# A change to a kernel

A Trainium2 kernel in Tile. Each change is traced through the code before it is run; then its result is given, and at the end why.

## The inputs

From the reference program:

~~~python
D_MODEL = 2048
BATCH = 1
SEQ = 256
DEPTH = 2
CHUNK = 64
Q_BLOCK = 128
N_MIXERS = 2
CONV_WIDTH = 31
N_HEADS = 16
QK_NOPE_DIM = 128
QK_ROPE_DIM = 64
V_HEAD_DIM = 128
Q_LORA_RANK = 512
KV_LORA_RANK = 512
D_FF = 4 * D_MODEL
ROPE_THETA = 10000.0
NORM_EPS = 1e-6
LN_EPS = 1e-5
N_CONV_LAYERS = (DEPTH + 1) // 2
N_MLA_LAYERS = DEPTH // 2
kernel_name = "hybrid_conformer_conv_mla_sqrelu_trunk"
_drawn_inputs = setup_inputs
def setup_inputs(seed: int = 0) -> dict:
    key = jax.random.key(seed)
    ks = iter(jax.random.split(key, 32))
    f32 = jnp.float32
    def dense(shape, fan_in):
        return jax.random.normal(next(ks), shape, f32) * (fan_in ** -0.5)
    def gain(shape):
        return 1.0 + 0.02 * jax.random.normal(next(ks), shape, f32)
    def bias(shape):
        return 0.02 * jax.random.normal(next(ks), shape, f32)
    Nc, Nm, D = N_CONV_LAYERS, N_MLA_LAYERS, D_MODEL
    x = jax.random.normal(next(ks), (BATCH, SEQ, D), f32)
    positions = jnp.broadcast_to(jnp.arange(SEQ, dtype=jnp.int32)[None, :], (BATCH, SEQ))
    return {
        "x": x,
        "positions": positions,
        "norm_mixer_g": gain((DEPTH, D)),
        "norm_mlp_g": gain((DEPTH, D)),
        "conv_w_pw1": dense((Nc, D, 2 * D), D),
        "conv_b_pw1": bias((Nc, 2 * D)),
        "conv_w_dw": dense((Nc, CONV_WIDTH, D), CONV_WIDTH),
        "conv_b_dw": bias((Nc, D)),
        "conv_ln_g": gain((Nc, D)),
        "conv_ln_b": bias((Nc, D)),
        "conv_w_pw2": dense((Nc, D, D), D),
        "conv_b_pw2": bias((Nc, D)),
        "mla_w_in": dense((Nm, D, Q_LORA_RANK + KV_LORA_RANK + QK_ROPE_DIM), D),
        "mla_q_norm_g": gain((Nm, Q_LORA_RANK)),
        "mla_kv_norm_g": gain((Nm, KV_LORA_RANK)),
        "mla_w_q_up": dense((Nm, Q_LORA_RANK, N_HEADS * (QK_NOPE_DIM + QK_ROPE_DIM)), Q_LORA_RANK),
        "mla_w_kv_up": dense((Nm, KV_LORA_RANK, N_HEADS * (QK_NOPE_DIM + V_HEAD_DIM)), KV_LORA_RANK),
        "mla_w_o": dense((Nm, N_HEADS * V_HEAD_DIM, D), N_HEADS * V_HEAD_DIM),
        "mlp_w1": dense((DEPTH, D, D_FF), D),
        "mlp_w2": dense((DEPTH, D_FF, D), D_FF),
        "final_norm_g": gain((D,)),
    }
def setup_inputs(seed=0):
    import zlib
    import numpy as np
    out = dict(_drawn_inputs(seed))
    spreads = {}
    factors = {'norm_mixer_g': 4.019,
     'conv_b_pw1': 4.105,
     'conv_ln_g': 3.94,
     'conv_ln_b': 4.626,
     'conv_b_pw2': 2.671,
     'mla_q_norm_g': 8.0,
     'mla_kv_norm_g': 8.0,
     'final_norm_g': 2.905}
    for name, (base, spread) in spreads.items():
        noise = np.random.default_rng([zlib.crc32(name.encode()), seed]).standard_normal(out[name].shape)
        drawn = base * np.exp(spread * noise) if base else spread * noise
        out[name] = __import__('jax').numpy.asarray(drawn.astype(out[name].dtype))
    for name, factor in factors.items():
        out[name] = (out[name] * factor).astype(out[name].dtype)
    return out
~~~

## The kernel

This version passes the check below. Parts that the changes do not touch are left out, as marked.

~~~python
import math
from contextlib import ExitStack
from fractions import Fraction
import concourse.bass as bass
import concourse.tile as tile
from concourse import mybir
from concourse._compat import with_exitstack
from concourse.masks import make_identity
F32 = mybir.dt.float32
F32R = mybir.dt.float32r
BF16 = mybir.dt.bfloat16
I32 = mybir.dt.int32
# ... lines 13 to 15 left out
P = 128
D = 2048
KC = D // P
T = 2
S = T * P
FF = 4 * D
NB = 512
NNB = D // NB
W = 31
PAD = W - 1
H = 16
DN = 128
# ... lines 28 to 32 left out
PARTS = 4
PAD_CONST = 24
PAD_VECS = 16
PAD_SMALL = 8
PAD_RIGHT = 40
PAD_XT = 16
PAD_ASIDE = 16
PAD_KV = 48
PAD_STATS = 48
PAD_O = 16
WB = 6
LOOK = WB // 2 - 1
LAST_PE = 18
BUT_ONE_PE = 8
SIDE = 2
LAST_SIDE = (3, 6, 6)
JOIN = 14
LEAD = 7
# ... lines 51 to 60 stand in the diff
EPS = 1e-6
LN_EPS = 1e-5
SCALE = (DN + DR) ** -0.5
NEG = -1.0e30
TWO_PI = 2.0 * math.pi
def two_pi_parts(n, bits=6):
    rest = Fraction("6.283185307179586476925286766559005768394338798750")
    parts, lsb = [], Fraction(1, 8)
    for _ in range(n):
        q = (rest // lsb) * lsb
        parts.append(float(q))
        rest -= q
        lsb /= 1 << bits
    return parts
PI_PARTS = two_pi_parts(9)
@with_exitstack
def trunk_kernel(
# ... lines 78 to 97 left out
    mlp_w1: bass.AP,
    mlp_w2: bass.AP,
# ... lines 100 to 102 left out
):
# ... lines 104 to 107 left out
    wpool = ctx.enter_context(tc.tile_pool(name="wpool", bufs=2))
    small = ctx.enter_context(tc.tile_pool(name="small", bufs=1))
    psum, psum_cx = {}, [ExitStack()]
    def repool(name, **banks):
        psum_cx[0].close()
        psum_cx[0] = ExitStack()
        psum.clear()
        for kind, n in banks.items():
            psum[kind] = psum_cx[0].enter_context(tc.tile_pool(name=kind + name, bufs=n, space=PSUM, reuse_waits="tile"))
# ... lines 117 to 123 left out
    def nm(s):
        uid[0] += 1
        return f"{s}_{uid[0]}"
    def acc_tile():
        return psum["acc"].tile([P, NB], F32, tag="acc", name=nm("acc"))
    def tr_tile():
        return psum["tr"].tile([P, NB], F32, tag="tr", name=nm("tr")) if "tr" in psum else acc_tile()
    def load(srcs, nj, pool=None):
        shape = [P, nj, sum(src.shape[-1] for src in srcs)]
        if pool is None:
            raw = wpool.tile(shape, F32, tag="raw", name=nm("raw"), bufs=3)
        else:
            raw = pool.tile(shape, F32, tag="more", name=nm("raw"), bufs=1)
        at = 0
        for src in srcs:
            nc.sync.dma_start(raw[:, :, at : at + src.shape[-1]], src)
            at += src.shape[-1]
        return raw
    def split_half(raw, h, eng):
        _, nj, cols = raw.shape
# ... lines 144 to 146 left out
        nc.scalar.activation(hi, raw[:, js, :], AF.Copy)
        eng.tensor_tensor(lo, raw[:, js, :], hi.bitcast(F32), op=ALU.subtract)
        return hi, lo
    def split(raw, eng):
        half = raw.shape[1] // 2
        parts = [split_half(raw, h, eng) for h in range(2)]
# ... lines 153 to 158 left out
    def rows(w, k0, nk, c0, n):
        return w[k0 * P : (k0 + nk) * P, c0 : c0 + n].rearrange(
            "(j p) n -> p j n", p=P
        )
# ... lines 163 to 166 left out
    def hi_part(ps, hi, scale=1.0):
        nc.scalar.activation(hi, ps, AF.Copy, scale=scale)
    def lo_part(ps, hi, lo, scale=None):
        if scale is None:
# ... lines 171 to 175 left out
    def rsqrt(ms, n, eps, name):
# ... lines 177 to 179 left out
        nc.vector.tensor_scalar(v, ms, scalar1=eps, scalar2=None, op0=ALU.add)
# ... lines 181 to 184 left out
        nc.vector.scalar_tensor_tensor(out=y, in0=t, scalar=1.5, in1=y, op0=ALU.add, op1=ALU.mult)
# ... lines 186 to 189 left out
    def keep_warm(src, n):
        pt = acc_tile()
        for i in range(n):
            nc.tensor.transpose(pt[:, i % 4 * P : (i % 4 + 1) * P], src, ident)
    def rms_rstd(ssq, n_parts, dim, name):
        ms = small.tile([P, T], F32, tag=f"ms{name}", name=nm("ms"))
        if n_parts > 1:
            nc.vector.tensor_reduce(ms, ssq, axis=AX.X, op=ALU.add)
# ... lines 198 to 201 left out
    def to_T(src, k0, hi, lo, gain, pt=None):
        pt = pt if pt is not None else tr_tile()
        for j in range(2):
            for t in range(T):
                nc.tensor.transpose(
                    pt[:, j * S + t * P : j * S + (t + 1) * P],
                    src[:, t, (k0 + j) * P : (k0 + j + 1) * P],
# ... lines 209 to 216 left out
    xs = main.tile([P, T, D], F32, name="xs")
    for h in range(2):
        for t in range(T):
            (nc.sync, nc.scalar)[t].dma_start(
                xs[:, t, h * (D // 2) : (h + 1) * (D // 2)],
                x[0, t * P : (t + 1) * P, h * (D // 2) : (h + 1) * (D // 2)],
# ... lines 223 to 229 left out
        at = 0
# ... lines 231 to 238 left out
        at = 0
# ... lines 240 to 242 left out
    n_vecs, n_vecs2 = (sum(r for _, r in v) for v in (vec_rows, vec_rows2))
# ... lines 244 to 249 left out
    def right_pool(name, bufs):
        xt_cx[0].close()
        xt_cx[0] = ExitStack()
        return xt_cx[0].enter_context(tc.tile_pool(name=name, bufs=bufs, side="right", reuse_waits="tile"))
    ctx.callback(lambda: xt_cx[0].close())
    def open_xt(name, pad=0):
        pool = right_pool(name, 1)
        xt[:] = [
            pool.tile([P, KC // NNB, 2 * S], F32R, name=nm("xt")) for _ in range(NNB)
# ... lines 259 to 261 left out
    xh = lambda k: xt[k // 4][:, k % 4, :S]
# ... lines 263 to 265 left out
    xh_kt = lambda k, t: xh(k)[:, t * P : (t + 1) * P]
    xl_kt = lambda k, t: xl(k)[:, t * P : (t + 1) * P]
    def residual_stage(last, gain, r_scale=None):
        ssq = small.tile([P, T, NNB], F32, tag="ssq", name=nm("ssq"), bufs=2) if last else None
        def add(n, ps, t):
            sl = slice(n * NB, (n + 1) * NB)
            if r_scale is None:
                nc.vector.tensor_tensor(xs[:, t, sl], ps[t], xs[:, t, sl], op=ALU.add)
            else:
                nc.vector.scalar_tensor_tensor(
                    out=xs[:, t, sl], in0=ps[t], scalar=r_scale[:, t : t + 1], in1=xs[:, t, sl],
                    op0=ALU.mult, op1=ALU.add,
                )
        def prepare(n, only=None):
            sl = slice(n * NB, (n + 1) * NB)
            if last:
                if gain is not None:
                    for j in range(2):
                        to_T(xs, 4 * n + 2 * j, xh, xl, gain)
                for t in range(T) if only is None else [only]:
                    nc.scalar.activation(spare[-1](), xs[:, t, sl], AF.Square, accum_out=ssq[:, t, n : n + 1])
        return ssq, add, prepare
    def product_A(w, k_lo, nk, hi, lo, add, prepare, blocks=range(NNB), due=(), finish=None, before=None):
        due = list(due)
        for n in blocks:
            ps = [acc_tile() for _ in range(T)]
            n_end = 3 if finish is not None and n == blocks[-1] else 0
# ... lines 293 to 297 left out
            for u in range(nk // 4):
                wjs.append(load_split([rows(w, k_lo + 4 * u, 4, n * NB, NB)], 4))
# ... lines 300 to 304 left out
                while due:
                    prepare(due.pop(0))
                if u == 0 and n_end:
                    before()
            if n_end:
                for t in range(T):
                    for u in range(nk // 4 - n_end, nk // 4):
                        products(u, t)
                    add(n, ps, t)
                    prepare(n, t)
                    finish(t)
            else:
                for t in range(T):
                    add(n, ps, t)
                due.append(n)
        while due:
            prepare(due.pop(0))
    NPAIR = FF // P // PARTS // 2
    A11, A22, A12, S3, S1, S2, S4 = range(7)
    class Unit:
# ... lines 325 to 332 stand in the diff
        return [hi, lo]
    def split_into(parts, src):
        nc.scalar.activation(parts[0], src, AF.Copy)
        nc.vector.tensor_tensor(parts[1], src, parts[0].bitcast(F32), op=ALU.subtract)
    def stream(chunks, todo, blocked, pool):
        units = list(dict.fromkeys(unit for unit, _ in chunks))
        raws, parts, homes = {}, {}, {}
        def start(home):
            if len(raws) < len(units):
                unit = units[len(raws)]
                homes[unit] = home
                raws[unit] = load([unit.src], unit.nj, home)
        done = [0]
        def next_step():
            if todo and (todo[0] not in blocked or blocked[todo[0]]()):
                todo.pop(0)()
        def prep():
            n = done[0]
            if n == len(chunks):
                return
# ... lines 353 to 363 stand in the diff
            start(home)
        for n, (unit, c) in enumerate(chunks):
            chunk = unit.chunks[c]
            while done[0] < min(n + WB, len(chunks)):
                for _ in range(2 if len(todo) > 4 else 1):
                    next_step()
                prep()
            if done[0] == len(chunks):
                for fn in todo[: 2 if n < len(chunks) - 1 else None]:
                    todo.remove(fn)
                    fn()
            chunk.run(parts[unit])
            if chunk.now is not None:
                chunk.now()
            todo += chunk.after
        while todo:
            todo.pop(0)()
# ... lines 381 to 387 stand in the diff
            return first_tiles.pop("f", None) or mp.tile([P, 8, P], F32, tag="W", name=nm("W"), bufs=1)
        def up_units(hs, q, p, extra):
            sevens = SEVENS[layer][q]
# ... lines 391 to 396 stand in the diff
                        split_into(parts[h], raw[:, 8 * h : 8 * h + 8, :])
                    def run(parts):
                        if not ps:
# ... lines 400 to 411 stand in the diff
                    def out():
                        if b == 0:
                            held["u"] = u_tile()
                        nc.scalar.activation(held["u"][:, b, :], ps[0], AF.Relu)
# ... lines 416 to 422 stand in the diff
                n_s[0] += 1
# ... lines 424 to 429 stand in the diff
                    nc.scalar.activation(v, v, AF.Square)
                    held["src"], shape = v, [P, 2, S]
                held["hl"] = [mp.tile(shape, F32R, tag="s" + c, name=nm("s" + c), bufs=N_S) for c in "hl"]
            def forms():
                if p in sevens:
                    f = held["f"]
                    nc.vector.tensor_tensor(
                        f[:, 4:6, :], f[:, 0:1, :].broadcast_to([P, 2, P]), f[:, 1:3, :], op=ALU.subtract
                    )
                    nc.vector.tensor_tensor(f[:, 6, :], f[:, 1, :], f[:, 5, :], op=ALU.subtract)
                    nc.vector.tensor_tensor(f[:, 7, :], f[:, 3, :], f[:, 6, :], op=ALU.subtract)
# ... lines 441 to 446 stand in the diff
            sevens = SEVENS[layer][q]
            last_seven = max(sevens)
            last_plain = max((p for p in range(NPAIR) if p not in sevens), default=None)
            last = q == PARTS - 1
            if last and not made_stage:
                made_stage.append(residual_stage(True, next_gain, r2))
            nssq, _, prepare = made_stage[0] if last else (None, None, None)
            na, nb = 2 * n2, 2 * n2 + 1
            ends = (1, nb), (1, na), (0, nb), (0, na)
            banks, seen = held
            outs = {(1, nb): "P2", (1, na): "Q3", (0, nb): "P4", (0, na): "Q0"}
            tail = last and n2 == NNB // 2 - 1 and finish is not None
            kept, kept_uv = [], []
            def xs_add(n, src, t):
                sl = slice(n * NB, (n + 1) * NB)
                nc.vector.scalar_tensor_tensor(
                    out=xs[:, t, sl], in0=src, scalar=r2[:, t : t + 1], in1=xs[:, t, sl], op0=ALU.mult, op1=ALU.add
                )
            def mm(name, sh, sl, mh, ml, stop):
# ... lines 466 to 468 left out
                seen.add(name)
            def plain(p, k, part, n, t):
                gh, gl = (a[:, k, t * P : (t + 1) * P] for a in hs[p])
                bs = n - na
                mm(outs[t, n], gh, gl, part[0][:, bs, :], part[1][:, bs, :], (last or (t, n) == (0, na)) and p == last_plain and k == 1)
            def early():
# ... lines 475 to 478 left out
                def second():
                    xs_add(nb, banks["P1"], 1)
# ... lines 481 to 484 left out
                def fourth():
                    sums_left.clear()
                    xs_add(na, u, 1)
                    xs_add(na, v, 0)
                return [first, second, third, fourth]
            def end():
                if not last:
                    xs_add(na, banks.pop("Q0"), 0)
                    seen.remove("Q0")
                    return
                for t, n in ((0, nb), (1, nb), (1, na), (0, na)):
                    xs_add(n, banks[outs[t, n]], t)
                pre.extend((prepare, n) for n in (na, nb))
            def finale():
                before(nssq)
                for t in range(T):
                    for n in (nb, na):
                        for p, parts in kept:
                            for k in range(2):
                                plain(p, k, parts[k], n, t)
# ... lines 505 to 507 left out
            def next_prepare():
                if pre:
                    fn, n = pre.pop(0)
                    fn(n)
            def plain_unit(p):
                def chunk(k):
                    def prep(raw, parts):
                        parts[k] = hi_lo(2)
                        split_into(parts[k], raw[:, k, :].rearrange("p (b n) -> p b n", b=2))
                    def run(parts):
                        if tail and p >= NPAIR - 3:
                            if k == 0:
                                kept.append((p, parts))
                            if p == last_plain and k == 1:
                                finale()
                            return
                        for t, n in ends:
                            plain(p, k, parts[k], n, t)
                    after = []
                    if p == NPAIR - 2 and last and n2 == NNB // 2 - 1:
                        after = [next_prepare]
                    if k == 1 and p == last_plain and not tail:
# ... lines 530 to 537 stand in the diff
                    def fn(parts):
                        for name, f, key, i in names:
                            part = parts[key]
                            mm(name, *gh_gl(f), part[0][:, i, :], part[1][:, i, :],
# ... lines 542 to 547 stand in the diff
                def close_two():
                    for t, n in ((1, nb), (1, na)):
                        xs_add(n, banks[outs[t, n]], t)
                def close_four():
                    while todo and last:
                        todo.pop(0)()
                    first, *others = early()
                    if not last:
                        xs_add(nb, banks["P4"], 0)
# ... lines 557 to 584 stand in the diff
                    ),
                    Chunk(t13, run([("Q5", S1, "t13", 0), ("Q7", S3, "t13", 1)])),
                    Chunk(
                        t24, run([("Q6", S2, "t24", 0), ("P4", A22, "t24", 1)]),
                        now=(close_four if closing else leave if not last and n2 == q % 2 else None),
                    ),
# ... lines 591 to 598 stand in the diff
        with ExitStack() as cx:
            mp = cx.enter_context(tc.tile_pool(name=f"mp{layer}", bufs=1, reuse_waits="tile"))
            todo, chunks = [], []
            mp.tile([P, PAD_ASIDE], F32, name="pad_aside")
            aside = mp.tile([P, S], F32R, name="aside")
            mp.tile([P, 64 - PAD_ASIDE], F32, name="pad_aside2")
            spare.append(lambda: mp.tile([P, 2, NB], F32, tag="W", name=nm("W"), bufs=1)[:, 0, :])
            def norm():
                r = rms_rstd(ssq, NNB, D, "n")
# ... lines 608 to 643 stand in the diff
        cv = cx.enter_context(tc.tile_pool(name="cv", bufs=1, reuse_waits="tile"))
        cv2 = cx.enter_context(tc.tile_pool(name="cv2", bufs=2, reuse_waits="tile"))
        squares_to = cv.tile([P, NB], F32, name="squares_to")
        spare.append(lambda: squares_to)
        vecs_cv = cv.tile([P, n_vecs - 4 * KC], F32, name="vecs_cv")
        vecs2_cv = cv.tile([P, 2 * KC], F32, name="vecs2_cv")
        b_pw1 = vecs_cv[:, 0 : 2 * KC]
        b_dw = vecs_cv[:, 2 * KC : 3 * KC]
        ln_g = vecs2_cv[:, 0:KC]
        ln_b = vecs2_cv[:, KC : 2 * KC]
        g_q = vecs2[:, 0 : QR // P]
        g_kv = vecs2[:, QR // P :]
        NW = W * KC // 4
        w_dw = cv.tile([P, W * KC], F32, name="w_dw")
        vecs_rows = stage_rows(cv, vec_rows, nc.scalar)
        xn = cv.tile([P, T, D], F32, tag="tok", name="xn")
        b2 = cv.tile([P, D], F32, name="b2")
        cn = cv.tile([P, T, D], F32, tag="tok", name="cn")
# ... lines 662 to 665 left out
        UC = 2
        NU = UC * KC
        raws, wjs = {}, {}
        def conv_load(n):
            if n < NU:
                c, k = n // UC, n % UC * 8
                raws[n] = load(
                    [rows(conv_w_pw1[0], k, 8, c * P, P), rows(conv_w_pw1[0], k, 8, D + c * P, P)], 8
                )
            elif n < NU + KC // 2:
                raws[n] = load([rows(conv_w_pw2[0], 2 * (n - NU), 2, 0, 2 * NB)], 2)
        def conv_half(n, h):
            if n < NU + KC // 2:
                wjs[n, h] = split_half(raws[n], h, nc.gpsimd if 0 < n + h and (n, h) < (NU + 1, 1) else nc.vector)
# ... lines 680 to 682 left out
        def conv_w(n, j):
            half = raws[n].shape[1] // 2
            hi, lo = wjs[n, j // half]
            return hi[:, j % half, :], lo[:, j % half, :]
        def conv_mm(c, k0, nk=4):
            for k in range(k0, k0 + nk):
                wh, wl = conv_w(UC * c + k // 8, k % 8)
                for b in range(2):
                    bs = slice(b * P, (b + 1) * P)
                    o = pss[c][b][:, :S]
                    nc.tensor.matmul(o, wh[:, bs], xh(k), start=k == 0, stop=False)
                    nc.tensor.matmul(o, wh[:, bs], xl(k), start=False, stop=False)
                    nc.tensor.matmul(o, wl[:, bs], xh(k), start=False, stop=k == KC - 1)
# ... lines 696 to 699 left out
        def sum_tile():
            return psum["sum"].tile([P, NB], F32, tag="sum", name=nm("sum"))
# ... lines 702 to 705 left out
        def glu(c):
# ... lines 707 to 709 left out
            va, ga = pss.pop(c)
            nc.scalar.activation(sg, ga[:, :S], AF.Sigmoid, bias=b_pw1[:, KC + c : KC + c + 1])
            if c == KC - 1:
                nc.vector.scalar_tensor_tensor(
                    out=ub[:, PAD:], in0=va[:, :S], scalar=b_pw1[:, c : c + 1], in1=sg, op0=ALU.add, op1=ALU.mult
# ... lines 715 to 719 left out
        def product(c, w):
            pr = cv2.tile([P, S], F32, tag="tp", name=nm("tp"), bufs=sum(LAST_SIDE))
            nc.scalar.activation(pr, ubs[c][:, w : w + S], AF.Copy, scale=tap(c, w))
            return pr
        def diag(c, w):
# ... lines 725 to 729 left out
            nc.scalar.activation(dg, ident, AF.Copy, scale=tap(c, w))
# ... lines 731 to 733 left out
        def last_products(w0, w1):
            for w in range(w0, w1):
# ... lines 736 to 738 left out
        def but_one_products():
            but_one_sum.append(acc_tile()[:, :S])
# ... lines 741 to 745 left out
        def start_sum(c):
# ... lines 747 to 753 left out
            else:
                pcs[c] = acc_tile()[:, :S]
                o = sum_tile()[:, :S]
                last_sum.append(o)
# ... lines 758 to 763 left out
        def side_sum(c):
            ps = sides[c]
            step = 1
            while step < len(ps):
                for i in range(0, len(ps) - step, 2 * step):
                    nc.gpsimd.tensor_tensor(ps[i], ps[i], ps[i + step], op=ALU.add)
                step *= 2
        def dve_tap(c):
            w = left[c].pop(0)
            out = pcs[c]
            if w is None:
                nc.vector.tensor_tensor(out, out, sides[c][0], op=ALU.add)
                return
            if c == KC - 1 and w == LAST_PE + n_side(c):
                nc.vector.tensor_scalar(
                    out, ubs[c][:, w : w + S], scalar1=tap(c, w), scalar2=b_dw[:, c : c + 1],
                    op0=ALU.mult, op1=ALU.add,
                )
                return
            if not left[c]:
                if c >= KC - 2:
                    half = cv2.tile([P, S], F32, tag="half", name=nm("half"), bufs=1)
                    nc.vector.scalar_tensor_tensor(
                        out=half, in0=ubs[c][:, w : w + S], scalar=tap(c, w), in1=out, op0=ALU.mult, op1=ALU.add
                    )
                    nc.vector.tensor_tensor(ca_part(c), (last_sum if c == KC - 1 else but_one_sum)[0], half, op=ALU.add)
                    return
                out = ca_part(c)
            nc.vector.scalar_tensor_tensor(
                out=out, in0=ubs[c][:, w : w + S], scalar=tap(c, w), in1=pcs[c], op0=ALU.mult, op1=ALU.add
            )
        def dve_taps(c, fill):
            n, last = 0, turns.get("last")
            lead = 0 if c in (0, KC - 1) else LEAD
            while sum(len(v) for v in left.values()) > rest(c):
# ... lines 799 to 801 left out
                if ready[-1] == KC - 1 and len(left[KC - 1]) == 1 and len(ready) > 1:
                    ready.pop()
                k = next((k for k in ready[:2] if k != last), None)
                if fill and (k is None or n >= FILL_AT[c == KC - 1]):
                    fill.pop(0)()
                if k is None:
                    k = ready[0]
                if c == KC - 1 and k == c and len(left[c]) == 1:
                    while fill:
                        fill.pop(0)()
# ... lines 812 to 818 left out
                last = turns["last"] = k
                n += 1
            while fill:
                fill.pop(0)()
# ... lines 823 to 831 left out
        def ln_stats(c):
            fill = []
            if c % 2 == 1:
                ct = cts[c // 2]
                for t in range(T):
                    fill.append(
                        lambda t=t: nc.vector.bn_stats(stats[:, t, c // 2, :], ct[:, t * S : (t + 1) * S])
                    )
                fill.append(lambda: nc.scalar.activation(
                    cn[:, :, (c - 1) * P : (c + 1) * P], ct.rearrange("p (t n) -> p t n", t=T), AF.Copy
                ))
            return fill
# ... lines 844 to 846 left out
        for i in range(4):
            w_rows.append(cv.tile([P, P], F32, tag="stage", name=nm("stage"), bufs=6))
# ... lines 849 to 853 left out
        with tc.manual_schedule():
            warm(AF.Sqrt)
            xst = cv.tile([P, NNB, 6], F32, name="xst")
# ... lines 857 to 859 left out
            for h in range(2):
                hs = slice(h * D // 2, (h + 1) * D // 2)
                nc.scalar.activation(xn[:, 1, hs], xs[:, 1, hs], AF.Square, accum_out=xsq[:, h : h + 1])
            for n in range(NNB):
                nc.vector.bn_stats(xst[:, n, :], xs[:, 0, n * NB : (n + 1) * NB])
            turn((vecs, vecs_cv), vecs_rows)
            keep_warm(xs[:, 1, D - P :], N_WARM)
            nc.vector.bn_aggr(xmv, xst.rearrange("p a b -> p (a b)"))
            nc.vector.tensor_tensor(ms0[:, 0:1], xmv[:, 0:1], xmv[:, 0:1], op=ALU.mult)
            nc.vector.tensor_tensor(ms0[:, 0:1], ms0[:, 0:1], xmv[:, 1:2], op=ALU.add)
            nc.vector.tensor_scalar(
                ms0[:, 1:2], xsq[:, 0:1], scalar1=xsq[:, 1:2], scalar2=1.0 / D, op0=ALU.add, op1=ALU.mult
            )
            r0 = rsqrt(ms0, T, EPS, "n")
            def norm0(n):
                for t in range(T):
                    nc.vector.tensor_scalar(
                        xn[:, t, n * NB : (n + 1) * NB], xs[:, t, n * NB : (n + 1) * NB],
                        scalar1=r0[:, t : t + 1], scalar2=None, op0=ALU.mult,
                    )
            def turn0(n):
                for j in range(2):
                    pt = acc_tile() if n == 2 else sum_tile() if n == 1 or j == 1 else None
                    to_T(xn, 4 * n + 2 * j, xh, xl, g_mix[0], pt)
            for n in range(NNB):
# ... lines 885 to 890 left out
            pss[0] = [acc_tile() for _ in range(2)]
# ... lines 892 to 906 left out
            for c in range(1, KC + 1):
# ... lines 908 to 912 left out
                fill = ln_stats(c - 4 if c < KC else KC - 3) if c > 3 else []
                fill, copies = fill[:T], fill[T:]
# ... lines 915 to 992 left out
            for m in range(NP):
# ... lines 994 to 997 left out
                for j in range(2):
# ... lines 999 to 1001 left out
                    wh, wl = conv_w(NU + m, j)
# ... lines 1003 to 1014 left out
        ssq, add, prepare = residual_stage(True, g_mlp[0])
# ... lines 1016 to 1020 left out
    with tc.tile_pool(name="rt", bufs=1, reuse_waits="tile") as rt:
# ... lines 1022 to 1030 left out
        MAGIC = 1.5 * 2.0**23
# ... lines 1032 to 1035 left out
        def turns(dst, src, unit):
            nc.vector.tensor_scalar(
                dst, src, scalar1=1.0 / (TWO_PI * unit), scalar2=MAGIC, op0=ALU.mult, op1=ALU.add
# ... lines 1039 to 1071 left out
    with ExitStack() as cx:
        at = cx.enter_context(tc.tile_pool(name="at", bufs=1, reuse_waits="tile"))
# ... lines 1074 to 1087 left out
        HG = 4
# ... lines 1089 to 1093 left out
        units, pieces = [], {}
        def unit(key, srcs, shape):
# ... lines 1096 to 1104 left out
        def q_units(g):
            hs = slice(g * HG, (g + 1) * HG)
# ... lines 1107 to 1121 left out
        raws, parts = {}, {}
        def u_load(n):
            if n < len(units):
                srcs, shape = units[n]
                raw = raws[n] = wpool.tile(shape, F32, tag="raw", name=nm("raw"), bufs=3)
# ... lines 1127 to 1150 left out
        at.tile([P, PAD_KV], F32, name="pad_kv")
# ... lines 1152 to 1192 left out
        def kv_piece(g, i, c):
# ... lines 1194 to 1200 left out
            if c < 2:
                o = po[:, :S]
                ns = slice(c * (DN + DV), c * (DN + DV) + DN)
                for j in range(NJ):
                    wh, wl = w_at(key, j)
# ... lines 1206 to 1209 left out
            else:
# ... lines 1211 to 1213 left out
                for j in range(NJ):
                    wh, wl = (a.rearrange("p (h n) -> p h n", h=2)[:, :, DN:] for a in w_at(key, j))
                    mm3(o, kvh[:, j, ts], kvl[:, j, ts], wh, wl, j == 0, j == NJ - 1)
                nc.vector.tensor_copy(vvs[g][:, t, 2 * i * DV : 2 * (i + 1) * DV], po[:, : 2 * DV])
        def qn_piece(g, i):
# ... lines 1219 to 1225 left out
            for j in range(NJ):
                wh, wl = w_at(key, j)
# ... lines 1228 to 1231 left out
        def qp_piece(g, t):
# ... lines 1233 to 1236 left out
            for j in range(NJ):
                wh, wl = w_at(key, j)
# ... lines 1239 to 1257 left out
        def qp_turn(g, m):
# ... lines 1259 to 1268 left out
            hs = slice(2 * m, 2 * m + 2)
            o = pt.rearrange("p (i n) -> p i n", i=2)
            nc.scalar.activation(qpAs[g][:, hs, :], o, AF.Copy)
            nc.scalar.activation(qpB[g % 2][:DR, hs, :], o[:DR], AF.Copy)
# ... lines 1273 to 1304 left out
        def weights(h):
            pr, zs = prs[h], zss.pop(h)
# ... lines 1307 to 1310 left out
        def weights_turn(h):
            pr = prs.pop(h)
# ... lines 1313 to 1316 left out
            nc.scalar.activation(pT, pt[:, : 3 * P], AF.Copy)
        def values(h):
            g, i = divmod(h, HG)
            pT = pTs.pop(h)
# ... lines 1321 to 1329 left out
        def o_piece(k):
            m, j = divmod(k, 2)
            if k == 0:
                ps_o.extend([[acc_tile() for _ in range(T)] for _ in range(2)])
            start_unit(("o", m), j)
            wh, wl = w_at(("o", m), j)
            for b in range(2):
                bs = slice(b * NB, (b + 1) * NB)
                for t in range(T):
                    mm3(ps_o[b][t], oh_kt(k, t), ol_kt(k, t), wh[:, bs], wl[:, bs], k == 0, k == H - 1)
        with tc.manual_schedule():
# ... lines 1341 to 1347 left out
            ps = [[acc_tile() for _ in range(2)] for _ in range(T)]
            for k in range(KC):
# ... lines 1350 to 1352 left out
                if k in (4, 8):
                    due.pop(0)()
                if k == KC - 4:
                    r = rms_rstd(ssq, NNB, D, "n")
                wh, wl = w_at(("kv", u), j)
                for t in range(T):
                    for i in range(2):
                        ns = slice(i * NKV, (i + 1) * NKV)
                        mm3(ps[t][i][:, :NKV], xh_kt(k, t), xl_kt(k, t), wh[:, ns], wl[:, ns], k == 0, k == KC - 1)
            for t in range(T):
                for i in range(2):
                    nc.scalar.activation(
                        ckv[:, t, i * NKV : (i + 1) * NKV], ps[t][i][:, :NKV], AF.Copy, scale=r[:, t : t + 1]
                    )
            ps = [acc_tile() for _ in range(T)]
            for k in range(KC):
# ... lines 1369 to 1372 left out
                wh, wl = w_at(("q", u), j)
                for t in range(T):
                    mm3(ps[t], xh_kt(k, t), xl_kt(k, t), wh, wl, k == 0, k == KC - 1)
                if k == 0:
                    sq = squares(ckv, KR)
                if k == 3:
                    normed(ckv, KR, sq)
                    kps = []
                    for t in range(T):
# ... lines 1382 to 1387 left out
                        kps.append(hhl.rearrange("p a b -> p (a b)").bitcast(F32))
# ... lines 1389 to 1392 left out
                if k == 13:
# ... lines 1394 to 1397 left out
                    nc.scalar.activation(kpA, pt[:, :S], AF.Copy)
                    nc.scalar.activation(kpB[:DR, :], pt[:DR, S:], AF.Copy)
            cq = at.tile([P, T, QR], F32, tag="cx", name="cq")
            for t in range(T):
                nc.scalar.activation(cq[:, t, :], ps[t], AF.Copy, scale=r[:, t : t + 1])
            sq = squares(cq, QR)
            gp.append(right_pool("gp", 2))
# ... lines 1405 to 1428 left out
            for g in range(NG):
                for i in range(HG):
                    h = g * HG + i
                    n = -(-len(work) // (HG - i))
                    todo, work = work[:n], work[n:]
                    scores(h)
                    piece(todo.pop(0))
                    prefetch(1)
                    piece(todo.pop(0))
# ... lines 1438 to 1445 left out
                    for w in todo:
# ... lines 1447 to 1461 left out
        ssq, add, prepare = residual_stage(True, g_mlp[1])
        for b in range(2):
            for t in range(T):
                add(b, ps_o[b], t)
        product_A(mla_w_o[0], 0, H, oh_kt, ol_kt, add, prepare, range(2, NNB), range(2))
    fin = {}
    def load_gain():
        fp = right_pool("fin", 1)
        fin["g"] = gf = fp.tile([P, D], F32, name="gf")
        nc.scalar.dma_start(gf, final_norm_g.rearrange("(a n) -> a n", a=1).partition_broadcast(P))
    def gained(t, n):
        sl = slice(n * NB, (n + 1) * NB)
        nc.vector.tensor_tensor(xs[:, t, sl], xs[:, t, sl], fin["g"][:, sl], op=ALU.mult)
    def finish(ssq, t):
# ... lines 1476 to 1479 left out
        n = NNB - 1
        nc.vector.scalar_tensor_tensor(
            out=part[t], in0=ssq[:, t, n : n + 1], scalar=1.0 / D, in1=part[t], op0=ALU.mult, op1=ALU.add
        )
        n = NNB - 2
        nc.vector.tensor_scalar(v, ssq[:, t, n : n + 1], scalar1=1.0 / D, scalar2=part[t], op0=ALU.mult, op1=ALU.add)
# ... lines 1486 to 1488 left out
        nc.vector.tensor_scalar(q, q, scalar1=-0.5, scalar2=1.5, op0=ALU.mult, op1=ALU.add)
        nc.vector.tensor_tensor(y, y, q, op=ALU.mult)
        for n in range(NNB):
            ob = xs[:, t, n * NB : (n + 1) * NB]
            if n >= NNB // 2:
                nc.vector.scalar_tensor_tensor(
                    out=ob, in0=ob, scalar=y, in1=fin["g"][:, n * NB : (n + 1) * NB], op0=ALU.mult, op1=ALU.mult
                )
            else:
                nc.scalar.activation(ob, ob, AF.Copy, scale=y)
            nc.sync.dma_start(out[0, t * P : (t + 1) * P, n * NB : (n + 1) * NB], ob)
    part = []
    def before(ssq):
        for t in range(T):
            m = small.tile([P, 1], F32, tag="msp", name=nm("msp"), bufs=2)
            nc.vector.tensor_reduce(m, ssq[:, t, : NNB // 2], axis=AX.X, op=ALU.add)
            nc.vector.tensor_scalar(m, m, scalar1=1.0 / D, scalar2=EPS, op0=ALU.mult, op1=ALU.add)
            part.append(m)
            for n in range(NNB // 2):
                gained(t, n)
    mlp(1, ssq, None, finish, before, load_gain)
_INS = [
    "x", "positions", "norm_mixer_g", "norm_mlp_g", "conv_w_pw1", "conv_b_pw1", "conv_w_dw", "conv_b_dw",
    "conv_ln_g", "conv_ln_b", "conv_w_pw2", "conv_b_pw2", "mla_w_in", "mla_q_norm_g", "mla_kv_norm_g",
    "mla_w_q_up", "mla_w_kv_up", "mla_w_o", "mlp_w1", "mlp_w2", "final_norm_g",
]
def kernel(**inputs):
    import numpy as np
    import concourse.bacc as bacc
    from concourse.bass_utils import run_bass_kernel_spmd
# ... lines 1519 to 1524 stand in the diff
        args.append(nc.dram_tensor(f"in_{name}", a.shape, mybir.dt.from_np(a.dtype), kind="ExternalInput").ap())
    args.append(nc.dram_tensor("out_0", (1, S, D), F32, kind="ExternalOutput").ap())
    with tile.TileContext(nc) as tc:
        trunk_kernel(tc, *args)
    r = run_bass_kernel_spmd(nc, [arrays], core_ids=[0])
    return r.results[0]["out_0"]
~~~

## The check

Each version is built for the chip and then run in the instruction-level simulator with its race detector on. The run must end, and the outputs must be finite and agree with the reference within bounds. A version can fail by a data race, a semaphore race, a deadlock, NaN or inf, wrong values, a read of memory that it has not written, or a refusal by the build. The simulator fills memory that was never written with NaN and refuses most reads of bytes that still belong to an earlier tile. Tile gives a tile its slot at its first write; tiles of one tag take their slots in the order in which the code first writes them, while other ready work may be reordered; a deadlock over slots is found when the kernel is built.

## Change 1, to the kernel above

~~~diff
--- before.py
+++ after.py
@@ -51,10 +51,9 @@
 REST = (16, 18, 22)
 LAST_REST = (20, 16, 0)
 FILL_AT = (5, 15)
-ORDERS = "ST" * 8, "TS" * 8
-N_S, N_U = 10, 4
-SEVENS = tuple((tuple(range(8)),) * 3 + (last,) for last in ((0, 2, 4), (0, 2)))
-MADE = tuple((range(8),) * 3 + (last,) for last in ((0, 2, 1, 3, 4, 5, 6, 7),) * 2)
+AHEAD = 10
+N_S, N_U = 9, 3
+SEVENS = tuple((tuple(range(8)),) * 3 + (last,) for last in ((0, 1, 2, 3), (0, 1, 2)))
 N_WARM = 14
 N_WARM_LN = (4, 20, 6)
 TOKENS_AT = 3
@@ -325,8 +324,8 @@
         def __init__(self, src, nj, chunks):
             self.src, self.nj, self.chunks = src, nj, chunks
     class Chunk:
-        def __init__(self, prep, run, after=(), now=None, ahead=None):
-            self.prep, self.run, self.after, self.now, self.ahead = prep, run, after, now, ahead
+        def __init__(self, prep, run, after=(), now=None):
+            self.prep, self.run, self.after, self.now = prep, run, after, now
     def hi_lo(n):
         hi = wpool.tile([P, n, NB], F32R, tag="hi", name=nm("hi"), bufs=WB)
         lo = wpool.tile([P, n, NB], F32R, tag="lo", name=nm("lo"), bufs=WB)
@@ -353,11 +352,6 @@
             done[0] += 1
             unit, c = chunks[n]
             unit.chunks[c].prep(raws[unit], parts.setdefault(unit, {}))
-            if done[0] < len(chunks):
-                unit, c = chunks[done[0]]
-                if unit.chunks[c].ahead is not None:
-                    unit.chunks[c].ahead(raws[unit])
-                unit, c = chunks[n]
             if c == unit.last_read:
                 start(homes[unit])
         for home in (None, None, None, pool):
@@ -381,7 +375,7 @@
     def mlp(layer, ssq, next_gain, finish=None, before=None, last_w1=None):
         w1, w2 = mlp_w1[layer], mlp_w2[layer]
         r2 = small.tile([P, T], F32, tag="r2", name=nm("r2"), bufs=2)
-        made_stage, pre, first_tiles, blocked, n_s, sums_left = [], [], {}, {}, [0], []
+        made_stage, pre, first_tiles, blocked, n_s, sums_left, fills, open_f = [], [], {}, {}, [0], [], [], []
         def u_tile():
             return first_tiles.pop("u", None) or mp.tile([P, 2, S], F32, tag="U", name=nm("U"), bufs=N_U)
         def f_tile():
@@ -391,6 +385,7 @@
             held = {}
             def up_unit(b):
                 ps = []
+                follows = (q * NPAIR + p) * 2 + b > AHEAD
                 def chunk(h):
                     def prep(raw, parts):
                         parts[h] = [a.rearrange("p a (j n) -> p (a j) n", n=P) for a in hi_lo(2)]
@@ -400,12 +395,12 @@
                             ps.append(acc_tile()[:, :S])
                         wh, wl = parts.pop(h)
                         o = ps[0]
-                        xh_k = lambda k: xh(k) if k or (q, p, b) == (0, MADE[layer][0][0], 0) else aside
+                        xh_k = lambda k: aside if k == 0 and follows else xh(k)
                         for low in (h, 1 - h):
                             for j in range(8):
                                 k = 8 * h + j
                                 if low:
-                                    nc.tensor.matmul(o, wl[:, j, :], xh_k(k), start=False, stop=False)
+                                    nc.tensor.matmul(o, wl[:, j, :], xh(k), start=False, stop=False)
                                 else:
                                     nc.tensor.matmul(o, wh[:, j, :], xh_k(k), start=k == 0, stop=False)
                                     nc.tensor.matmul(o, wh[:, j, :], xl(k), start=False, stop=k == KC - 1)
@@ -416,7 +411,8 @@
                     if h == 0:
                         return Chunk(prep, run)
                     return Chunk(prep, run, [square, forms, part] + extra if b == 1 else [], now=out)
-                unit = Unit(rows(w1, 0, KC, ((q * NPAIR + p) * 2 + b) * P, P), KC, [chunk(h) for h in range(2)])
+                src = w1[(q * NPAIR + p) * 2 + b].rearrange("p (k n) -> p k n", n=P)
+                unit = Unit(src, KC, [chunk(h) for h in range(2)])
                 unit.last_read = 1
                 return unit
             def square():
@@ -424,6 +420,7 @@
                 v = held["u"]
                 if p in sevens:
                     held["f"] = f = f_tile()
+                    open_f.append(f)
                     nc.scalar.activation(f[:, 0:4, :].rearrange("p (b t) n -> p b (t n)", b=2), v, AF.Square)
                     held["src"], shape = f[:, 1:8, :], [P, 7, P]
                 else:
@@ -441,6 +438,7 @@
             def part():
                 hs[p] = held["hl"]
                 split_into(hs[p], held["src"])
+                open_f.clear()
             blocked[square] = lambda: n_s[0] < N_S and not (p in sevens and sums_left)
             return [up_unit(b) for b in range(2)]
         def down_units(hs, q, n2, held, final):
@@ -530,8 +528,8 @@
                         return Chunk(prep, run, now=end)
                     return Chunk(prep, run, after)
                 return [chunk(k) for k in range(2)], 1
-            def seven_unit(p):
-                x, tt = [], []
+            def seven_unit(p, src):
+                tt = []
                 gh_gl = lambda f: (a[:, f, :] for a in hs[p])
                 closing = final and p == last_seven
                 def run(names):
@@ -542,6 +540,8 @@
                                closing and (not last or name in ("P1", "Q5", "Q6", "Q7")))
                     return fn
                 def close_one():
+                    while open_f:
+                        todo.pop(0)()
                     sums_left.append(n2)
                     kept_uv.append(mp.tile([P, 2, NB], F32, tag="W", name=nm("W"), bufs=1))
                     nc.scalar.activation(kept_uv[0][:, 0, :], banks["P1"], AF.Copy)
@@ -557,28 +557,30 @@
                     todo[:0] = [first, *others]
                 def leave():
                     n_s[0] -= 1
-                def sums(raw):
-                    x.append(raw.rearrange("p j (b n) -> p (j b) n", b=2))
-                    tt.extend(mp.tile([P, 2, NB], F32, tag=c, name=nm(c), bufs=1) for c in ("T", "V"))
-                    nc.vector.tensor_tensor(
-                        tt[0], x[0][:, 0:1, :].broadcast_to([P, 2, NB]), x[0][:, 1:3, :], op=ALU.add
-                    )
+                def fill():
+                    tt.append(mp.tile([P, 2, NB], F32, tag="T", name=nm("T"), bufs=2))
+                    nc.gpsimd.dma_start(tt[0], src[:, 0:1, :].broadcast_to([P, 2, NB]))
+                    nc.gpsimd.dma_start(tt[0], src[:, 1:3, :], accum_op=ALU.add)
+                fills.append(fill)
                 def one(raw, parts):
                     parts["one"] = hi_lo(1)
-                    split_into(parts["one"], x[0][:, 1:2, :])
-                    nc.vector.tensor_tensor(tt[1][:, 0, :], tt[0][:, 0, :], x[0][:, 2, :], op=ALU.add)
+                    tt.append(mp.tile([P, 2, NB], F32, tag="V", name=nm("V"), bufs=1))
+                    split_into(parts["one"], raw[:, 0:1, :])
+                    nc.vector.tensor_tensor(tt[1][:, 0, :], tt[0][:, 0, :], raw[:, 1, :], op=ALU.add)
                 def two(raw, parts):
                     parts["two"] = hi_lo(2)
-                    split_into(parts["two"], x[0][:, 2:4, :])
-                    nc.vector.tensor_tensor(tt[1][:, 1, :], tt[1][:, 0, :], x[0][:, 3, :], op=ALU.add)
+                    split_into(parts["two"], raw[:, 1:3, :])
+                    nc.vector.tensor_tensor(tt[1][:, 1, :], tt[1][:, 0, :], raw[:, 2, :], op=ALU.add)
                 def t13(raw, parts):
                     parts["t13"] = hi_lo(2)
                     split_into(parts["t13"], tt[0])
+                    if fills:
+                        fills.pop(0)()
                 def t24(raw, parts):
                     parts["t24"] = hi_lo(2)
                     split_into(parts["t24"], tt[1])
                 return [
-                    Chunk(one, run([("P1", A11, "one", 0)]), now=close_one if closing else None, ahead=sums),
+                    Chunk(one, run([("P1", A11, "one", 0)]), now=close_one if closing else None),
                     Chunk(
                         two, run([("Q3", S4, "two", 0), ("P2", A12, "two", 1)]),
                         now=close_two if closing and not last else None,
@@ -591,8 +593,13 @@
                 ], 1
             made = []
             for p in range(NPAIR):
-                chunks, last_read = seven_unit(p) if p in sevens else plain_unit(p)
-                unit = Unit(rows(w2, 2 * (q * NPAIR + p), 2, na * NB, 2 * NB), 2, chunks)
+                src = w2[q * NPAIR + p, n2]
+                if p in sevens:
+                    chunks, last_read = seven_unit(p, src.rearrange("p (i n) -> p i n", n=NB))
+                    unit = Unit(src[:, NB:].rearrange("p (i n) -> p i n", n=NB), 3, chunks)
+                else:
+                    chunks, last_read = plain_unit(p)
+                    unit = Unit(src.rearrange("p (j n) -> p j n", j=2), 2, chunks)
                 unit.last_read = last_read
                 made.append(unit)
             return made
@@ -608,36 +615,35 @@
                 nc.vector.tensor_tensor(r2, r, r, op=ALU.mult)
             def put(unit, cs=None):
                 chunks.extend((unit, c) for c in (range(len(unit.chunks)) if cs is None else cs))
-            def ups(hs, q):
-                end = norm if q == 0 else last_w1 if q == PARTS - 1 else None
-                return [
-                    unit for p in MADE[layer][q]
-                    for unit in up_units(hs, q, p, [end] if p == MADE[layer][q][-1] and end is not None else [])
-                ]
-            hs, run = {}, ({}, set())
-            for unit in ups(hs, 0):
-                put(unit)
+            extras = {
+                (0, 1): [lambda: second_copy()],
+                (0, AHEAD // 2 - 1): [norm],
+                (PARTS - 1, NPAIR - 1): [last_w1] if last_w1 is not None else [],
+            }
+            def second_copy():
+                nc.scalar.activation(aside, xh(0).bitcast(F32), AF.Copy)
+            hs = [{} for _ in range(PARTS)]
+            tiles = [
+                unit for q in range(PARTS) for p in range(NPAIR)
+                for unit in up_units(hs[q], q, p, extras.get((q, p), []))
+            ]
+            pairs, run = [], ({}, set())
             for q in range(PARTS):
-                now, hs = hs, {}
-                more = ups(hs, q + 1) if q < PARTS - 1 else []
                 for n2 in ((0, 1) if q % 2 else (1, 0)):
                     final = q == PARTS - 1 or n2 == 1 - q % 2
-                    units = down_units(now, q, n2, run, final)
-                    sevens = [p for p in SEVENS[layer][q]]
-                    plain = [p for p in range(NPAIR) if p not in sevens]
-                    if more:
-                        for c in ORDERS[not final]:
-                            put(more.pop(0) if c == "T" else units[(sevens if c == "S" else plain).pop(0)])
-                        if not final:
-                            assert not more and not sevens and not plain
-                    else:
-                        for unit in units:
-                            put(unit)
+                    pairs += down_units(hs[q], q, n2, run, final)
                     if final:
                         run = ({}, set())
+            for _ in range(AHEAD):
+                put(tiles.pop(0))
+            while pairs:
+                if tiles:
+                    put(tiles.pop(0))
+                put(pairs.pop(0))
             with tc.manual_schedule():
-                nc.scalar.activation(aside, xh(0).bitcast(F32), AF.Copy)
                 first_tiles.update(u=u_tile(), f=f_tile())
+                for _ in range(2):
+                    fills.pop(0)()
                 stream(chunks, todo, blocked, mp)
             return made_stage[0][0], [lambda fn=fn, n=n: fn(n) for fn, n in pre]
     with ExitStack() as cx:
@@ -1519,6 +1525,11 @@
     nc = bacc.Bacc("TRN2", target_bir_lowering=False, num_devices=1, dynamic_dma_scratch_size=1024)
     arrays, args = {}, []
     given = {name: np.ascontiguousarray(inputs[name]) for name in _INS}
+    w1, w2 = given["mlp_w1"], given["mlp_w2"]
+    w1 = w1.reshape(2, KC, P, FF // P, P).transpose(0, 3, 2, 1, 4)
+    w2 = w2.reshape(2, FF // P // 2, 2, P, NNB // 2, 2, NB).transpose(0, 1, 4, 3, 2, 5, 6)
+    given["mlp_w1"] = np.ascontiguousarray(w1).reshape(2, FF // P, P, D)
+    given["mlp_w2"] = np.ascontiguousarray(w2).reshape(2, FF // P // 2, NNB // 2, P, 4 * NB)
     given["inv_freq"] = (10000.0 ** (-np.arange(0, DR, 2, dtype=np.float64) / DR)).astype(np.float32)[None, :]
     for name, a in given.items():
         arrays[f"in_{name}"] = a
~~~

### Trace

1. The diff, hunk by hunk.
- Constants: `AHEAD = 10`, `N_S` 10→9, `N_U` 4→3; the last part's sevens become (0..3) and (0..2); `ORDERS` and `MADE` go.
- `Chunk` loses `ahead`, and `stream` loses its call.
- `up_unit`: `aside` replaces `xh(0)` only for tile index > 10 and only in the `wh` product; the source is the new `w1` layout.
- `open_f` spans `square` to `part`; `close_one` drains it.
- `seven_unit`: T (bufs=2) is filled by two gpsimd DMAs, the second accumulating; V is made in `one`; raw holds three blocks.
- `mlp`: new interleave; `second_copy` and `norm` become extras; two fills come first.
- `kernel`: the host relays out w1 and w2.

2. Does w1's layout match? `reshape(2, KC, P, FF // P, P).transpose(0, 3, 2, 1, 4)` gives [layer, column tile, row in k, k, n], stored (2,64,128,2048). `w1[(q * NPAIR + p) * 2 + b]` viewed "p (k n) -> p k n" is k row blocks by 128 columns, which is what `rows(w1, 0, KC, tile*P, P)` gave. Both describe the same elements.

3. w2: axes become layer, pair (32), n2, P, j, b, 512. `w2[q * NPAIR + p, n2]` is [128,2048] holding x0..x3 with index 2j+b. A plain unit views it with j=2, giving [P,2,1024] as before. A seven's raw is `src[:, NB:]`, so raw[0..2] = x1,x2,x3. `one` splits raw[:,0:1] = x1 and adds raw[:,1] = x2 to T0; `two` splits raw[:,1:3] = x2,x3 and adds x3 to V0. The old code used x[1:2], x[2], x[2:4], x[3]. Every index agrees, and raw is last read by chunk 1, matching the returned `1`.

4. T: DMA one writes x0 to both rows, and DMA two adds x1,x2. Result: x0+x1, x0+x2, as the old `sums`. Is an accumulating DMA legal here? The Trainium skill's DMA page ties accumulation to SWDGE, which is `nc.gpsimd`; both sides are F32, the source broadcast repeats only on the read side, and the destination names each element once. That page also warns that an accumulate must wait for the earlier DMA's semaphore. Both write the same tile `tt[0]`, a write-after-write that Tile tracks, and Tile makes all semaphores. Descriptors: 256 rows of 2 KiB in the first, 16 per engine, at most the same in the second. The builder call already has `dynamic_dma_scratch_size=1024`; the skill does not give the ring's behaviour at that size, so this stays a residual doubt.

5. Who writes T before its first read? `fills` is appended in order of q, n2, p, the order in which `put(pairs.pop(0))` streams. Fills 0 and 1 run before `stream`; unit 0's t13 runs fill 2 after its split has read T0; unit k's t13 runs fill k+2. So fill k always precedes `one` of unit k, and tt[0] is T, tt[1] is V. Layer 0 has 56 sevens: 2 + 54 pops, then `if fills` stops. Slot k mod 2 is freed by readers (`one`, `t13`) already in the code. The single V slot's last reader, t24, is prepped before the next `one`. No cycle.

6. `aside`: `second_copy` enters todo after tile 3 runs, behind square, forms and part. At least one step goes per chunk, so it runs during tiles 4 and 5. Tile 11, chunk 26 onward, is the first reader: `follows` is index > 10. The low products with xh(0) read the same values.

7. Are the hidden activations ready? Before pair i, tiles 0..10+i are put. Pair 16q+p of the first pass needs tile 16q+2p+1, so p ≤ 9 suffices. Tightest trip, p=7: in the first three parts tile 16q+15 precedes pair 16q+5, leaving two sevens and two tiles, 12 chunks, for three steps; in the last part no tiles are left and both pairs are plain, leaving 4 chunks for the three steps. First trip: p=0's part is done among the first 10 tiles.

8. Do nine s slots suffice? At the end of a first pass squares made = 8q+9, released 8q: nine live. The ninth square sees n_s = 8 < 9 and may run. The next needs tile 16q+19, put before pair 16q+9, after pair 16q+8's `leave` restored 8. At the second pass's end 8q+13 are made and 8q+8 released: five. The last part ends with eight. Since `leave` follows the run of t24, the code's order of reads and new writes holds. `close_four`'s unguarded drain at pair 51 (layer 0) sees 31−24 = 7 live, so it cannot overfill.

9. U with three slots: a pair takes U at b==0 and finishes with it at square (or part if plain). The next pair starts 2 chunks later during the lead-in and about 6 later afterwards, against three steps; at most two U are live, so at least one slot is spare.

10. The W slot (bufs=1) is shared by f and `kept_uv`. Could `close_one` write W between square and part? In trip 16q+7 of the first three parts, tile 16q+17 has just queued its three; the step before chunk `one` runs square, so f is open. `while open_f: todo.pop(0)()` runs forms and part, and part clears `open_f`. These are the head of todo, since square was the head. Later sevens wait on `sums_left` until `fourth`. The tile just before the closing pair was the suspicion; the added drain answers it.

11. PSUM banks at the same junction: only one tile now separates the passes, where there were two. After `close_four`, first and second run with the tile's two chunks, third before the next `one`, fourth before `two`. The new P1 matmul comes after `second`, which reads the old P1; P2 and Q3 were drained in `close_two`; Q5, Q7 and Q6, P4 are rewritten only in t13 and t24, after all four steps. Lines inside `first` and `third` are left out, but they are all traced before those rewrites.

12. Other ends. `norm` follows tile 9 and so precedes the first close at pair 7. `last_w1` follows tile 63's part, after the last read of xt. Layer 1's tail p ≥ 5 is still plain, keeping six hi/lo tiles, WB = 6. In layer 0 the next_prepare chunk p=6 is plain; between closing at p=3 and it come six chunks for four early steps, so W is free for `spare`.

13. Space: T adds 4096 B; one fewer s pair saves 2×3584 B and one fewer U saves 2048 B. The pool shrinks by 5120 B, and raw stays at most 8 KiB.

14. Weighing: no printed line leads to a failure. The riskiest new access is the accumulate into T; Tile's tracking of `tt[0]` orders it after the first fill, and `fills.pop(0)()` after the t13 split orders its reuse. The slot of W closes on `while open_f`. The doubt left is the software DMA ring at its small scratch size. The version is forecast to pass.

Verdict before the run: it passes the check (chance of passing: 82 in 100).

### Result

The version passed the check. It also gave the right result on a Trainium2 chip.

## Why change 1 passed

A near version deadlocked:

~~~text
DeadlockException: Deadlock detected!
Tile T_746_5474 (needed by I-5475, InstDMACopy from kernel.py::558) is waiting for a slot of tag 'T' of pool 'mp0' (bufs=2); all of that tag's slots are held by T_707_5250, T_725_5356.
Tile W_737_5436 (needed by I-5437, InstActivation from kernel.py::543) is waiting for a slot of tag 'W' of pool 'mp0' (bufs=1); all of that tag's slots are held by W_731_5423.
Tile raw_743_5462 (needed by I-5463, InstDMACopy from kernel.py::138) is waiting for a slot of tag 'more' of pool 'mp0' (bufs=1); all of that tag's slots are held by raw_704_5238.
If the tiles on a line above must be live at the same time, raise bufs= for their tag or give some of them another tag.
[cut]
~~~

From that version to this one:

~~~diff
--- before.py
+++ after.py
@@ -54,5 +54,5 @@
 AHEAD = 10
 N_S, N_U = 9, 3
-SEVENS = tuple((tuple(range(8)),) * 3 + (last,) for last in ((0, 1, 2, 4), (0, 2, 4)))
+SEVENS = tuple((tuple(range(8)),) * 3 + (last,) for last in ((0, 1, 2, 3), (0, 1, 2)))
 N_WARM = 14
 N_WARM_LN = (4, 20, 6)
@@ -376,5 +376,5 @@
         w1, w2 = mlp_w1[layer], mlp_w2[layer]
         r2 = small.tile([P, T], F32, tag="r2", name=nm("r2"), bufs=2)
-        made_stage, pre, first_tiles, blocked, n_s, sums_left, fills = [], [], {}, {}, [0], [], []
+        made_stage, pre, first_tiles, blocked, n_s, sums_left, fills, open_f = [], [], {}, {}, [0], [], [], []
         def u_tile():
             return first_tiles.pop("u", None) or mp.tile([P, 2, S], F32, tag="U", name=nm("U"), bufs=N_U)
@@ -421,4 +421,5 @@
                 if p in sevens:
                     held["f"] = f = f_tile()
+                    open_f.append(f)
                     nc.scalar.activation(f[:, 0:4, :].rearrange("p (b t) n -> p b (t n)", b=2), v, AF.Square)
                     held["src"], shape = f[:, 1:8, :], [P, 7, P]
@@ -438,4 +439,5 @@
                 hs[p] = held["hl"]
                 split_into(hs[p], held["src"])
+                open_f.clear()
             blocked[square] = lambda: n_s[0] < N_S and not (p in sevens and sums_left)
             return [up_unit(b) for b in range(2)]
@@ -539,4 +541,6 @@
                     return fn
                 def close_one():
+                    while open_f:
+                        todo.pop(0)()
                     sums_left.append(n2)
                     kept_uv.append(mp.tile([P, 2, NB], F32, tag="W", name=nm("W"), bufs=1))
~~~

The easiest place to break is where one down pass closes. `f_tile` and `kept_uv` both take tag "W" with `bufs=1`. At pair 7 of the first pass of each of the first three parts, the tile put just before it queues `square, forms, part`. One step before chunk `one` can run `square`, which writes f into W. `close_one` then writes W again through `nc.scalar.activation(kept_uv[0][:, 0, :], ...)`, while f's remaining readers, `forms` and `part`, are still in `todo`. The added `while open_f: todo.pop(0)()` issues them first, and `part` ends with `open_f.clear()`.

The near version lacks `open_f`. Its message has W_737_5436, needed by an InstActivation from kernel.py::543, waiting for W_731_5423. By the second diff's hunk headers, line 543 of the near version is the activation into `kept_uv[0]` in `close_one`, so the waiter is `kept_uv`; the holder, taken six names and thirteen numbers earlier, is f. `part` also copies f on the scalar engine, and `stream` runs inside `with tc.manual_schedule():`, which makes each engine issue its instructions in the order written, so a reader traced later on the waiting writer's engine cannot free the slot. The T and "more" lines are likely consequences: later fills and loads behind stalled readers. The rule comes from the code (one W slot, tracing order) and the message. The `SEVENS` edit leaves the first three parts alone and is not what guards this junction; the message names the line in `close_one`, not the part in which it stalled.

The trace in hindsight. Step 10 decided it: it found f open in W at `close_one` and closed it with the added drain, the very hazard in the near version's message. Step 12 is false in one count: "between closing at p=3 and it come six chunks". Plain units p=4 and p=5 have two chunks each, so four come before p=6. Its end still holds, since `todo[:0] = [first, *others]` puts the early steps ahead of the appended `next_prepare`. The space sum recounts: 4096 − 7168 − 2048 = −5120 B. Step 11 rested partly on left-out lines of `first` and `third`. The pass, with the right result on the chip, settles step 4's doubt over the accumulating DMA and small scratch for this kernel's inputs.

To carry over. When a reordered schedule brings a deferred chain closer to another writer of a one-slot tag, check that every reader of the open tile is issued before the next tile of that tag is written.
